# A change to a kernel

A Trainium2 kernel in raw Bass. Each change is traced through the code before it is run; then its result is given, and at the end why.

## The inputs

From the reference program:

~~~python
D_MODEL = 1024
BATCH = 1
SEQ = 256
DEPTH = 1
D_CONV = D_MODEL
CONV_WIDTH = 31
N_HEADS = 8
HEAD_DIM = 64
V_DIM = 2 * HEAD_DIM
ROT_DIM = HEAD_DIM // 4
ROPE_THETA = 500000.0
Q_BLOCK = 128
QK_W = N_HEADS * 2 * HEAD_DIM
V_W = N_HEADS * V_DIM
N_EXPERTS = 32
TOP_K = 4
D_FF = D_MODEL
SWIGLU_ALPHA = 1.702
SWIGLU_LIMIT = 7.0
EPS = 1e-6
IN_COLS = 2 * D_CONV + 2 * QK_W + V_W + 2 * D_MODEL
kernel_name = 'hybrid_conformer_diffattn_moe_block'
_drawn_inputs = setup_inputs
def setup_inputs(seed: int = 0) -> dict:
    key = jax.random.key(seed)
    ks = jax.random.split(key, 32)
    f32 = jnp.float32
    L = DEPTH
    def nrm(k, shape, scale):
        return jax.random.normal(k, shape, f32) * scale
    return {
        'x': nrm(ks[0], (BATCH, SEQ, D_MODEL), 1.0),
        'c': nrm(ks[1], (BATCH, D_MODEL), 1.0),
        'positions': (jnp.arange(SEQ, dtype=jnp.int32)[None, :]
                      + jax.random.randint(ks[2], (BATCH, 1), 0, 1024, dtype=jnp.int32)),
        'w_ada': nrm(ks[3], (L, D_MODEL, 6 * D_MODEL), 0.5 * D_MODEL ** -0.5),
        'b_ada': nrm(ks[4], (L, 6 * D_MODEL), 0.02),
        'norm1_g': 1.0 + nrm(ks[5], (L, D_MODEL), 0.1),
        'w_in': nrm(ks[6], (L, D_MODEL, IN_COLS), D_MODEL ** -0.5),
        'conv_w': nrm(ks[7], (L, CONV_WIDTH, D_CONV), CONV_WIDTH ** -0.5),
        'conv_b': nrm(ks[8], (L, D_CONV), 0.02),
        'conv_ln_g': 1.0 + nrm(ks[9], (L, D_CONV), 0.1),
        'conv_ln_b': nrm(ks[10], (L, D_CONV), 0.02),
        'w_conv_out': nrm(ks[11], (L, D_CONV, D_MODEL), D_CONV ** -0.5),
        'b_conv_out': nrm(ks[12], (L, D_MODEL), 0.02),
        'q_norm_g': 1.0 + nrm(ks[13], (L, HEAD_DIM), 0.1),
        'k_norm_g': 1.0 + nrm(ks[14], (L, HEAD_DIM), 0.1),
        'lambda_q1': nrm(ks[15], (L, HEAD_DIM), 0.1),
        'lambda_k1': nrm(ks[16], (L, HEAD_DIM), 0.1),
        'lambda_q2': nrm(ks[17], (L, HEAD_DIM), 0.1),
        'lambda_k2': nrm(ks[18], (L, HEAD_DIM), 0.1),
        'subln_g': 1.0 + nrm(ks[19], (L, V_DIM), 0.1),
        'w_attn_out': nrm(ks[20], (L, V_W, D_MODEL), V_W ** -0.5),
        'b_gate': nrm(ks[21], (L, 2 * D_MODEL), 0.02),
        'w_o': nrm(ks[22], (L, D_MODEL, D_MODEL), D_MODEL ** -0.5),
        'norm2_g': 1.0 + nrm(ks[23], (L, D_MODEL), 0.1),
        'w_router': nrm(ks[24], (L, D_MODEL, N_EXPERTS), D_MODEL ** -0.5),
        'b_router': nrm(ks[25], (L, N_EXPERTS), 0.01),
        'w_up': nrm(ks[26], (L, N_EXPERTS, D_MODEL, 2 * D_FF), D_MODEL ** -0.5),
        'b_up': nrm(ks[27], (L, N_EXPERTS, 2 * D_FF), 0.02),
        'w_down': nrm(ks[28], (L, N_EXPERTS, D_FF, D_MODEL), D_FF ** -0.5),
        'b_down': nrm(ks[29], (L, N_EXPERTS, D_MODEL), 0.02),
    }
def setup_inputs(seed=0):
    import zlib
    import numpy as np
    out = dict(_drawn_inputs(seed))
    spreads = {}
    factors = {'conv_b': 6.231,
     'conv_ln_g': 3.539,
     'conv_ln_b': 8.0,
     'b_conv_out': 6.887,
     'q_norm_g': 4.637,
     'k_norm_g': 5.349,
     'lambda_q1': 6.327,
     'lambda_k1': 8.0,
     'lambda_q2': 6.476,
     'lambda_k2': 8.0,
     'subln_g': 2.964,
     'b_gate': 8.0,
     'b_router': 4.571,
     'b_up': 8.0,
     'b_down': 8.0}
    for name, (base, spread) in spreads.items():
        noise = np.random.default_rng([zlib.crc32(name.encode()), seed]).standard_normal(out[name].shape)
        drawn = base * np.exp(spread * noise) if base else spread * noise
        out[name] = __import__('jax').numpy.asarray(drawn.astype(out[name].dtype))
    for name, factor in factors.items():
        out[name] = (out[name] * factor).astype(out[name].dtype)
    return out
~~~

## The kernel

This version passes the check below. Parts that the changes do not touch are left out, as marked.

~~~python
from contextlib import ExitStack
import concourse.bass as bass
from concourse import mybir
F32 = mybir.dt.float32
BF16 = mybir.dt.bfloat16
I32 = mybir.dt.int32
U32 = mybir.dt.uint32
ALU = mybir.AluOpType
ACT = mybir.ActivationFunctionType
AX = mybir.AxisListType.X
P = 128
T = 256
TT = T // P
D = 1024
KD = D // P
NB = 512
HEADS = 8
HD = 64
VD = 128
ROT = 16
HALF = ROT // 2
THETA = 500000.0
TAPS = 31
PAD = TAPS - 1
EXPERTS = 32
TOPK = 4
SLOTS = 64
UCOLS = 64
EPS = 1e-6
PARTS = 5
MEAN_AT, VAR_AT = 2, 4
ALPHA = 1.702
LIMIT = 7.0
LAM_INIT = 0.2
SUBLN = 1.0 - LAM_INIT
BLOCKF = KD * NB
RING = 6
NSLOT = 12
SLOTF = 2 * D
SPARE = 3
MASKED = -1e30
UNROUTED = -4096.0
TWO_PI = 6.283185307179586
TWO_PI_HI = 6.28125
TWO_PI_MID = 0.0019350051879882812
TWO_PI_LO = 3.0199159819567e-07
ROUND = 12582912.0
PI_F = 3.1415925
def build(nc, x, c, positions, w_ada, b_ada, norm1_g, w_in, conv_w, conv_b, conv_ln_g, conv_ln_b,
# ... lines 50 to 52 left out
    with ctx:
        def sb(name, shape, dt=F32):
            return ctx.enter_context(nc.sbuf_tensor(name, shape, dt))
        def sem(name):
            return ctx.enter_context(nc.semaphore(name))
        W = sb("weights", [P, RING * BLOCKF + SPARE * SLOTF])
        x_tok = sb("x_tok", [P, TT, D])
# ... lines 60 to 67 left out
        h1, q_tok = buf_c, buf_c
        oT = buf_c[:, :, :].rearrange("p a b -> p (a b)").rearrange("p (k t) -> p k t", k=KD)
        h1T, mixT = buf_d, buf_d
# ... lines 71 to 79 left out
        early = W[:, RING * BLOCKF:RING * BLOCKF + 4 * D]
        ada_bias = early[:, 0:3 * NB].rearrange("p (g n) -> p g n", g=3)
        g1_rows = early[:, 3 * NB:4 * NB]
        convw_rows = early[0:TAPS, 4 * NB:6 * NB]
        col_rows = early[0:32, 6 * NB:6 * NB + P]
# ... lines 85 to 113 left out
        modrow = modrow2[:, 0, :]
# ... lines 115 to 118 left out
        rowsel = sb("rowsel", [P, 4, P])
        ident = sb("ident", [P, P])
# ... lines 121 to 123 left out
        ones = sb("ones", [P, P])
# ... lines 125 to 127 left out
        c_act = sb("c_act", [P, KD, 32])
        convw = sb("convw", [P, KD, 32])
        cols = sb("cols", [P, 32])
# ... lines 131 to 136 left out
        rstd = sb("rstd", [P, 16])
# ... lines 138 to 167 left out
        PS = [ctx.enter_context(nc.psum_tensor(f"bank{i}", [P, NB], F32)) for i in range(8)]
        UP = [PS[0], PS[1]]
        DOWN, TR = PS[2], PS[3]
        Y = [[PS[4], PS[5]], [PS[6], PS[7]]]
        blk_full = [sem(f"blk_full{i}") for i in range(RING)]
        w_full = [sem(f"w_full{i}") for i in range(NSLOT)]
        w_free = sem("w_free")
        in_c, in_x, in_rows, in_cols, in_small, in_bias, in_norm2, in_moe, in_rowsb, in_eb, in_rows2 = (
            sem(n) for n in ("in_c", "in_x", "in_rows", "in_cols", "in_small", "in_bias", "in_norm2", "in_moe", "in_rowsb",
                             "in_eb", "in_rows2"))
        made = sem("constants_made")
        zeroed = sem("bias_rows_zeroed")
        c_ready, ada_done, modrow_ready, bc_done, h1_scaled = (
            sem(n) for n in ("c_ready", "ada_done", "modrow_ready", "bc_done", "h1_scaled"))
        h1_ready, colsT_done, cols_ready = (
            sem(n) for n in ("h1_ready", "colsT_done", "cols_ready"))
        bank_full = [sem(f"bank_full{i}") for i in range(4)]
        bank_free = [sem(f"bank_free{i}") for i in range(4)]
# ... lines 186 to 210 left out
        out_left, out_right, stored, u_step = sem("out_left"), sem("out_right"), sem("stored"), sem("u_step")
        def block_of(w, col):
            return w[0, :, col:col + NB].rearrange("(k p) n -> p k n", p=P)
        def ada_block(col):
            return w_ada[0, :, col:col + NB].rearrange("(p k) n -> p k n", k=KD)
        ADA_FIRST = (2, 3, 0, 1)
        blocks = [ada_block(NB * i) for i in ADA_FIRST]
# ... lines 218 to 220 left out
        ADA0 = [len(blocks), 0]
        blocks += [ada_block(NB * i) for i in range(4, 8)]
        QK0 = len(blocks)
        blocks += [block_of(w_in, NB * i) for i in range(4, 8)]
        ADA0[1] = len(blocks)
        blocks += [ada_block(NB * i) for i in range(8, 12)]
# ... lines 227 to 236 left out
        SHIFT = (RING - len(blocks)) % RING
        def place(n):
            return (n + SHIFT) % RING
        def blk(n):
            return W[:, place(n) * BLOCKF:(place(n) + 1) * BLOCKF].rearrange("p (k n) -> p k n", k=KD)
        loads_before = [sum(place(m) == place(n) for m in range(n + 1)) for n in range(len(blocks))]
        used = {}
        def used_by(n, use):
            used[n] = (bank_full[use % 4], use // 4 + 1)
        def wslot(i, spare=0):
            start = slice(i * SLOTF, (i + 1) * SLOTF)
            if i < SPARE:
                start = bass.ds(spare + i * SLOTF, SLOTF)
            return W[:, start].rearrange("p (k n) -> p k n", k=2)
        order = [("h1T", i) for i in range(4)] + [("conv", i) for i in range(8)]
# ... lines 252 to 266 left out
        use_of = {what: n for n, what in enumerate(order)}
        HT_USE = use_of["h1T", 0]
        CONV_USE = use_of["conv", 0]
        QK_USE = use_of["qk", 0]
        V_USE = use_of["v", 0]
        QKT_USE = use_of["qkT", 0]
        ADA_USE = [use_of["ada", 0], use_of["ada", 1]]
        YC_USE = [use_of["y_conv", i] for i in range(4)]
        OT_USE = use_of["oT", 0]
        YA_USE = use_of["y_attn", 0]
        MT_USE = use_of["mixT", 0]
        WO_USE = use_of["w_o", 0]
        H2T_USE = [use_of["h2T", i] for i in range(4)]
        LG_USE = [use_of["logits", i] for i in range(TT)]
        RT_USE = use_of["routing", 0]
        TOT_USE = use_of["totals", 0]
        CNT_USE = use_of["counts", 0]
        END_USE = use_of["ends", 0]
        UN_USE = use_of["units", 0]
        MEAN_USE, VAR_USE = use_of["mean", 0], use_of["var", 0]
        def gate_use(h):
            return use_of["gate", h]
        def aT_use(h):
            return use_of["aT", h]
        def o_use(h):
            return use_of["o", h]
        for i in range(4):
            used[i] = (ada_done, i + 1)
# ... lines 295 to 297 left out
            for gi in range(2):
                used[ADA0[gi] + i] = (ada_done, 4 + 3 * gi + i + 1)
# ... lines 300 to 305 left out
        def bank(use):
            return PS[use % 4]
        def full(eng, use):
            eng.wait_ge(bank_full[use % 4], use // 4 + 1)
        def fill(pe, use):
            if use >= 4:
                pe.wait_ge(bank_free[use % 4], use // 4)
        block = ctx.enter_context(nc.Block())
        @block.sync
        def _(sp):
            sp.dma_start(cT[:], c.rearrange("b (p k) -> p (b k)", k=KD)).then_inc(in_c, 16)
            sp.dma_start(ada_bias[:, 0, :],
                         b_ada[0:1, 0:4 * NB].rearrange("o (g n) -> g o n", g=4).to_broadcast([4, 32, NB])).then_inc(in_rows, 16)
            sp.dma_start(g1_rows[64:128, :],
                         norm1_g[0:1, :].rearrange("o (g n) -> g o n", g=2).to_broadcast([2, 32, NB])).then_inc(in_rows, 16)
            for n, src in enumerate(blocks):
                if n == 3:
                    sp.dma_start(x_tok[:], x[0].rearrange("(t p) d -> p t d", p=P)).then_inc(in_x, 16)
                if n >= RING:
                    sp.wait_ge(*used[n - RING])
                sp.dma_start(blk(n), src).then_inc(blk_full[place(n)], 16)
            def load_unit(e, wait, spare=0):
                for i in range(NSLOT):
                    wait(i)
                    pair = 2 * P * (i % 4)
                    if i < 8:
                        col = D * (i // 4)
                        src = w_up[0, e, pair:pair + 2 * P, col:col + D]
                    else:
                        src = w_down[0, e, pair:pair + 2 * P, :]
                    if not isinstance(e, int):
                        src = src.rearrange("o a n -> (o a) n")
                    sp.dma_start(wslot(i, spare), src.rearrange("(k p) n -> p k n", p=P)).then_inc(w_full[i], 16)
            load_unit(0, lambda i: sp.wait_ge(*used[len(blocks) - RING + i // 2]))
            sp.wait_ge(units_ready, 1)
            loads = sp.value_load(unit_i[0:1, 3 * UCOLS + 1:3 * UCOLS + 2], min_val=TOPK, max_val=EXPERTS)
            def slot_used(i, landed, before, before_last=None):
                if i < SPARE:
                    if before_last is not None:
                        sp.wait_ge(w_free, before_last * 9 + i + 1)
                    sp.wait_ge(w_full[i], landed)
                elif i % 4 == 3:
                    sp.wait_ge((up_done[0], up_done[1], down_done)[i // 4], before + 1)
                else:
                    sp.wait_ge(w_free, before * 9 + 3 * (i // 4) + i % 4 + 1)
            e1 = sp.value_load(unit_i[0:1, UCOLS + 1:UCOLS + 2], min_val=0, max_val=EXPERTS - 1)
            before1 = sp.value_load(unit_i[0:1, 2 * UCOLS + 1:2 * UCOLS + 2], min_val=0, max_val=46)
            sp.wait_ge(h2_high, TT)
            sp.wait_ge(h2_split, 3 * (TT - 1) + 1)
            load_unit(bass.ds(e1, 1), lambda i: slot_used(i, 16, before1), NSLOT * SLOTF)
            with sp.Fori(2, loads) as n:
                e = sp.value_load(unit_i[0:1, bass.ds(n + UCOLS, 1)], min_val=0, max_val=EXPERTS - 1)
                before = sp.value_load(unit_i[0:1, bass.ds(n + 2 * UCOLS, 1)], min_val=0, max_val=46)
                before_last = sp.value_load(unit_i[0:1, bass.ds(n + (2 * UCOLS - 1), 1)], min_val=0, max_val=46)
                spare = sp.value_load(load_spare[0:1, bass.ds(n, 1)], min_val=0, max_val=NSLOT * SLOTF)
                landed = sp.value_load(load_landed[0:1, bass.ds(n, 1)], min_val=16, max_val=16 * EXPERTS)
                load_unit(bass.ds(e, 1), lambda i: slot_used(i, landed, before, before_last), spare)
            for tt in range(TT):
                for i, part_ready in enumerate((out_left, out_right)):
                    cs = slice(NB * i, NB * i + NB)
                    sp.wait_ge(part_ready, tt + 1)
                    sp.dma_start(out[0, tt * P:(tt + 1) * P, cs], x_tok[:, tt, cs]).then_inc(stored, 16)
            sp.wait_ge(stored, 16 * 2 * TT)
        @block.gpsimd
        def _(pool):
            g = nc.gpsimd
            n = 0
            def step(ins):
                nonlocal n
                n += 1
                ins.then_inc(made, 1)
                pool.wait_ge(made, n)
            step(g.memset(ones[:], 1.0))
            step(g.memset(rowsel[:], 0.0))
            for gi in range(4):
                step(g.affine_select(out=rowsel[:, gi, :], in_=ones[:], pattern=[[0, P]], base=-32 * gi,
                                     channel_multiplier=1, compare_op=ALU.is_equal, fill=0.0))
# ... lines 383 to 413 left out
            def part(ins, sem_, n):
                ins.then_inc(sem_, 1)
                pool.wait_ge(sem_, n)
            def parts(dst, src, rest, sem_, n):
                part(g.tensor_copy(dst[0:96, :], src[0:96, :]), sem_, n + 1)
                part(g.tensor_tensor(rest[0:96, :], src[0:96, :], dst[0:96, :], ALU.subtract), sem_, n + 2)
                for q in (1, 2):
                    rows = slice(32 * q, 32 * q + 32)
                    part(g.tensor_copy(dst[rows, :], rest[rows, :]), sem_, n + 2 + q)
                part(g.tensor_tensor(dst[64:96, :], rest[64:96, :], dst[64:96, :], ALU.subtract), sem_, n + PARTS)
# ... lines 424 to 427 left out
            for gi in range(4):
                for q in range(4):
                    pool.dma_start(modb[32 * q:32 * q + 32, gi // 2:4:2, NB * (gi % 2):NB * (gi % 2) + NB],
                                   modrow2[32 * gi:32 * gi + 32, :, :]).then_inc(mod_ready, 16)
            for i in range(4):
                pool.wait_ge(bank_full[(OT_USE + i) % 4], (OT_USE + i) // 4 + 1)
            for piece in range(3):
                src = b_up[0, :, D * piece:D * piece + D] if piece < 2 else b_down[0]
                dst = ebias[:, D * piece:D * piece + D]
                for q in range(3):
                    pool.dma_start(ebias_f[32 * q:32 * q + 32, :], src).then_inc(in_eb, 16)
                pool.wait_ge(in_eb, 48 * (piece + 1))
                parts(dst, ebias_f, ebias_r, ebias_ready, PARTS * piece)
# ... lines 441 to 449 left out
        MADE = 1 + 1 + 4 + 1 + 1 + 1 + 2 + 1 + TT + (1 + 2) + (1 + 3) + 1 + 1 + 1 + HALF + 1
        @block.scalar
        def _(act_e):
            s = nc.scalar
            def load(dst, src, into):
                act_e.dma_start(dst, src).then_inc(into, 16)
            act_e.wait_ge(in_c, 16)
            s.activation(c_sig[:], cT[:], ACT.Sigmoid).then_inc(act_step, 1)
# ... lines 458 to 462 left out
            for i, w in enumerate((lambda_q1, lambda_k1, lambda_q2, lambda_k2)):
# ... lines 464 to 476 left out
            for tt in range(TT):
                s.activation(buf_k[:, tt, :], x_tok[:, tt, :], ACT.Square, accum_out=ssq[:, tt:tt + 1]).then_inc(x_ssq, 1)
            act_e.wait_ge(x_ssq, TT)
            act_e.wait_ge(zeroed, 1)
            s.activation(rstd[:, 0:TT], ssq[:, 0:TT], ACT.Sqrt, scale=1.0 / D, bias=eps[:]).then_inc(x_ssq, 1)
            for i in range(4):
                full(act_e, HT_USE + i)
                s.copy(h1T[:, 4 * (i // 2):4 * (i // 2) + 4, P * (i % 2):P * (i % 2) + P],
                       bank(HT_USE + i)[:, :].rearrange("p (k t) -> p k t", k=4)).then_inc(bank_free[(HT_USE + i) % 4], 1)
# ... lines 486 to 495 left out
            for i in range(8):
# ... lines 497 to 500 left out
                act_e.wait_ge(qk_ready, 2 * i + 1)
                s.activation(qk_ss[:, 1, :], qk_ss[:, 0, :], ACT.Sqrt, scale=1.0 / HD, bias=eps[:]).then_inc(glu_sig, 1)
            act_e.wait_ge(bias_step, PARTS)
            for i in range(4):
                full(act_e, V_USE + i)
                s.copy(v_tok[:, i % 2, NB * (i // 2):NB * (i // 2) + NB], bank(V_USE + i)[:, :]).then_inc(
                    bank_free[(V_USE + i) % 4], 1)
            for i in range(8):
# ... lines 509 to 512 left out
            def attended(h):
                use = aT_use(h)
                full(act_e, use)
                s.copy(aT[:], bank(use)[:, 0:384]).then_inc(bank_free[use % 4], 1)
                use = o_use(h)
                full(act_e, use)
                for tt in range(TT):
                    s.activation(qk_junk[:, P * tt:P * tt + P], bank(use)[:, P * tt:P * tt + P], ACT.Square,
                                 accum_out=ssq[:, tt * 8 + h:tt * 8 + h + 1]).then_inc(o_ready, 1)
# ... lines 522 to 584 left out
            with act_e.Fori(0, count) as u:
                def keep_act(a):
                    act_e.wait_ge(t_done[a], u + 1)
                    s.copy(actT[:, a, :, :], TR[:, T * a:T * a + T].rearrange("p (j s) -> p j s", j=2)).then_inc(
                        actT_ready[a], 1)
# ... lines 590 to 597 left out
                act_e.wait_ge(ct_done, u + 1)
                s.copy(Cmb, TR[:, 0:T]).then_inc(cmb_ready, 1)
            for tt in range(TT):
                act_e.wait_ge(combined, 2 * tt + 2)
                s.copy(x_tok[:, tt, NB:D], Y[tt][1][:, :]).then_inc(out_right, 1)
        @block.vector
        def _(dve):
            v = nc.vector
            n = 0
            def step(ins):
                nonlocal n
                n += 1
                ins.then_inc(dve_step, 1)
                dve.wait_ge(dve_step, n)
            step(v.memset(eps[:], EPS))
            step(v.memset(bias_f, 0.0))
            v.memset(col_rows, 0.0).then_inc(zeroed, 1)
            dve.wait_ge(act_step, 1)
            v.tensor_tensor(c_act[:], c_sig[:].unsqueeze(2).to_broadcast([P, KD, 32]),
                            cT[:].unsqueeze(2).to_broadcast([P, KD, 32]), ALU.mult).then_inc(c_ready, 1)
            dve.wait_ge(in_rows, 16 * 2)
            def first_row(n):
                gi = ADA_FIRST[n]
                rows = slice(32 * gi, 32 * gi + 32)
                dve.wait_ge(ada_done, n + 1)
                ins = v.tensor_tensor(modrow[rows, :], PS[n][rows, :], ada_bias[rows, 0, :], ALU.add)
                if gi >= 2:
                    step(ins)
                    ins = v.scalar_tensor_tensor(modrow[rows, :], modrow[rows, :], 1.0, g1_rows[rows, :], ALU.add, ALU.mult)
                ins.then_inc(modrow_ready, 1)
            for n_row in range(3):
                first_row(n_row)
            dve.wait_ge(x_ssq, TT + 1)
            step(v.reciprocal(rstd[:, 0:TT], rstd[:, 0:TT]))
            halves = [(tt, i) for i in range(2) for tt in range(TT)]
            for tt, i in halves:
                dve.wait_ge(bc_done, i + 1)
                v.scalar_tensor_tensor(h1[:, tt, NB * i:NB * i + NB], x_tok[:, tt, NB * i:NB * i + NB], rstd[:, tt:tt + 1],
                                       PS[6 + i][:, :], ALU.mult, ALU.mult).then_inc(h1_scaled, 1)
            first_row(3)
            for n_half, (tt, i) in enumerate(halves):
                hs = h1[:, tt, NB * i:NB * i + NB]
                dve.wait_ge(bc_done, i + 3)
                dve.wait_ge(h1_scaled, n_half + 1)
                v.tensor_tensor(hs, hs, PS[4 + i][:, :], ALU.add).then_inc(h1_ready, 1)
            dve.wait_ge(colsT_done, 1)
            step(v.tensor_copy(convw[:, :, 0:TAPS], PS[4][:, 0:KD * TAPS].rearrange("p (k w) -> p k w", k=KD)))
            step(v.tensor_copy(cols[:, 0:25], PS[5][:, 0:25]))
            v.tensor_scalar(cols[:, 25:26], cols[:, 24:25], SUBLN, None, ALU.mult).then_inc(cols_ready, 1)
            dve.wait_ge(cols_ready, 1)
            dve.wait_ge(in_small, 16 * 8)
            dve.wait_ge(made, MADE)
            step(v.tensor_copy(pos_f[:], pos_i[:]))
            ang = rope[:, 0, :, :]
# ... lines 652 to 677 left out
            def ada_row(gi):
                use = ADA_USE[gi]
                dve.wait_ge(in_rows2, 64)
                full(dve, use)
                v.tensor_tensor(modrow2[:, gi, :], bank(use)[:, :], ada_bias[:, 1 + gi, :], ALU.add).then_inc(bank_free[use % 4], 1)
            def glu_tile(k):
                use = CONV_USE + k
                dve.wait_ge(glu_sig, k + 1)
                v.tensor_tensor(u_conv[:, k, PAD:PAD + T], bank(use)[:, 0:T], sg_conv[:, k % 2, :],
                                ALU.mult).then_inc(bank_free[use % 4], 1)
# ... lines 688 to 722 left out
            for i in range(8):
# ... lines 724 to 731 left out
                if i == 0:
                    dve.wait_ge(bank_full[3], 1)
                v.tensor_tensor(dst, bank(use)[:, :].rearrange("p (g e) -> p g e", g=8),
                                qk_ss[:, 1, :].unsqueeze(2).to_broadcast([P, 8, HD]), ALU.mult).then_inc(bank_free[use % 4], 1)
                dve.wait_ge(bank_free[use % 4], use // 4 + 1)
                step(v.tensor_tensor(dst, dst, qk_g[:, which, :].unsqueeze(1).to_broadcast([P, 8, HD]), ALU.mult))
# ... lines 738 to 751 left out
            def keep_o(h):
                use = o_use(h)
                if h == 0:
                    full(dve, QKT_USE + 7)
                dve.wait_ge(o_ready, 2 * h + 2)
                v.tensor_copy(o_tok[:, :, VD * h:VD * h + VD],
                              bank(use)[:, 0:2 * VD].rearrange("p (t e) -> p t e", t=2)).then_inc(bank_free[use % 4], 1)
            def swish(k):
                dve.wait_ge(sw_sig, k + 1)
                step(v.tensor_scalar(conv_acc[:, k, :], conv_acc[:, k, :], cols[:, 8 + k:9 + k], cols[:, 16 + k:17 + k],
                                     ALU.mult, ALU.add))
                v.tensor_tensor(conv_acc[:, k, :], conv_acc[:, k, :], u_conv[:, k, 0:T], ALU.mult).then_inc(swish_ready, 1)
# ... lines 764 to 913 left out
            def make_pick(u):
                for tt in range(TT):
                    ins = v.tensor_scalar(pick[:, tt, :], iota_s[:, 0, :], upos[:, tt, bass.ds(u, 1)], None, ALU.is_equal)
                ins.then_inc(pick_ready, 1)
            def make_sel(u):
                v.tensor_copy(sel, onehot[:, bass.ds(u, 1)].to_broadcast([3 * EXPERTS, SLOTS])).then_inc(sel_ready, 1)
# ... lines 920 to 925 left out
            PER_UNIT = 4
            with dve.Fori(0, count) as u:
                def link(ins, k):
                    ins.then_inc(u_step, 1)
                    dve.wait_ge(u_step, u * PER_UNIT + k)
# ... lines 931 to 936 left out
                for a in range(2):
                    dve.wait_ge(up_done[a], u + 1)
                    pairs = UP[a][:, :].rearrange("p (f two) -> p f two", two=2)
                    v.tensor_scalar(glu, pairs[:, :, 0], LIMIT, None, ALU.min).then_inc(glu_ready[a], 1)
                    link(v.tensor_scalar(lin, pairs[:, :, 1], LIMIT, -LIMIT, ALU.min, ALU.max), 2 * a + 1)
                    dve.wait_ge(glu_ready[a], u + 1)
# ... lines 943 to 952 left out
            for tt in range(TT):
                dve.wait_ge(combined, 2 * tt + 1)
                v.tensor_copy(x_tok[:, tt, 0:NB], Y[tt][0][:, :]).then_inc(out_left, 1)
        @block.tensor
        def _(pe):
            t = nc.tensor
            def wait_block(n):
                pe.wait_ge(blk_full[place(n)], 16 * loads_before[n])
            pe.wait_ge(c_ready, 1)
            for n, gi in enumerate(ADA_FIRST):
                rows = slice(32 * gi, 32 * gi + 32)
                wait_block(n)
                for k in range(KD):
                    ins = t.matmul(PS[n][rows, :], c_act[:, k, :], blk(n)[:, k, :], start=(k == 0), stop=(k == KD - 1))
                ins.then_inc(ada_done, 1)
                if n == 0:
                    pe.wait_ge(made, MADE)
                pe.wait_ge(modrow_ready, n + 1)
                t.matmul(PS[4 + gi][:, :], rowsel[rows, gi, :], modrow[rows, :], start=True, stop=True).then_inc(bc_done, 1)
            for i in range(4):
                use = HT_USE + i
                fill(pe, use)
                tt = i % 2
                pe.wait_ge(h1_ready, i + 1)
                for k in range(4):
                    kk = 4 * (i // 2) + k
                    ins = t.transpose(bank(use)[:, P * k:P * k + P], h1[:, tt, P * kk:P * kk + P], ident[:])
                ins.then_inc(bank_full[use % 4], 1)
            pe.wait_ge(in_cols, 16 * 5)
            pe.wait_ge(h1_ready, 4)
            for k in range(KD):
                t.transpose(PS[4][:, TAPS * k:TAPS * k + TAPS], convw_rows[:, P * k:P * k + P], ident[0:TAPS, 0:TAPS])
            t.transpose(PS[5][:, 0:32], col_rows[:, :], ident[0:32, 0:32]).then_inc(colsT_done, 1)
            for i in range(4):
                pe.wait_ge(bank_free[(HT_USE + i) % 4], (HT_USE + i) // 4 + 1)
            for k in range(KD):
                use, n0 = CONV_USE + k, CONV0 + 2 * (k // 4)
                fill(pe, use)
                for half in range(2):
                    if k % 4 == 0:
                        wait_block(n0 + half)
                    for kk in range(KD):
                        ins = t.matmul(bank(use)[:, T * half:T * half + T], blk(n0 + half)[:, kk, P * (k % 4):P * (k % 4) + P],
                                       h1T[:, kk, :], start=(kk == 0), stop=(kk == KD - 1))
                ins.then_inc(bank_full[use % 4], 1)
            def proj(use, lhsT, tt, n, bias=None):
                fill(pe, use)
                if bias is not None:
                    t.matmul(bank(use)[:, :], bsel[:, bias, :], bias_b[:], start=True, stop=False)
                for k in range(KD):
                    ins = t.matmul(bank(use)[:, :], lhsT[:, k, P * tt:P * tt + P], blk(n)[:, k, :],
                                   start=(k == 0 and bias is None), stop=(k == KD - 1))
                ins.then_inc(bank_full[use % 4], 1)
            def ada_rows(gi):
                use = ADA_USE[gi]
                fill(pe, use)
                for i in range(4):
                    wait_block(ADA0[gi] + i)
                for i in range(4):
                    for k in range(KD):
                        ins = t.matmul(bank(use)[32 * i:32 * i + 32, :], c_act[:, k, :], blk(ADA0[gi] + i)[:, k, :],
                                       start=(k == 0), stop=(k == KD - 1))
                    ins.then_inc(*((ada_done, 1) if i < 3 else (bank_full[use % 4], 1)))
            ada_rows(0)
# ... lines 1017 to 1020 left out
            ada_rows(1)
# ... lines 1022 to 1025 left out
            for i in range(8):
# ... lines 1027 to 1029 left out
                col = 2 * (i % 4)
                pe.wait_ge(qk_ready, 16 if i >= 4 else 8)
                for hh in range(2):
                    for tt in range(TT):
                        ins = t.transpose(bank(use)[:, T * hh + P * tt:T * hh + P * tt + P],
                                          src[:, tt, P * (col + hh):P * (col + hh) + P], ident[:])
                ins.then_inc(bank_full[use % 4], 1)
            for i in range(8):
                if i >= 4:
# ... lines 1039 to 1083 left out
            def conv_out(i):
                if i % 2 == 0:
                    wait_block(COUT0 + i // 2)
                proj(YC_USE[i], conv_acc, i % 2, COUT0 + i // 2, 4 + i // 2)
# ... lines 1088 to 1190 left out
            def gather():
                for k in range(KD):
                    for tt in range(TT):
                        for i, part in enumerate(h2_parts):
                            ins = t.matmul(UP[0][:, SLOTS * k:SLOTS * k + SLOTS], part[:, tt, P * k:P * k + P],
                                           pick[:, tt, :], start=(tt == 0 and i == 0), stop=(tt == TT - 1 and i == 2))
                ins.then_inc(gathered, 1)
            def combine(done=None):
                for tt in range(TT):
                    for i in range(2):
                        rows = slice(SLOTS * i, SLOTS * i + SLOTS)
                        ins = t.matmul(Y[tt][i][:, :], Cmb[rows, P * tt:P * tt + P], oe[rows, :], start=False, stop=True,
                                       skip_group_check=True)
                        if done is not None:
                            ins.then_inc(done, 1)
# ... lines 1206 to 1211 left out
                def bias(bank_, col):
                    for i in range(2):
                        t.matmul(bank_[SLOTS * i:SLOTS * i + SLOTS, :], sel, ebias[:, col + NB * i:col + NB * i + NB],
                                 start=True, stop=False)
                def up_chunks(a, chunks, spare_at=0):
                    for k in chunks:
                        slot = 4 * a + k // 2
                        if k % 2 == 0:
                            pe.wait_ge(w_full[slot], landed)
                        for i in range(2):
                            ins = t.matmul(UP[a][SLOTS * i:SLOTS * i + SLOTS, :], xgT[:, k, :],
                                           wslot(slot, spare_at)[:, k % 2, NB * i:NB * i + NB], start=False,
                                           stop=(k == KD - 1))
                        if k % 2 and k < KD - 1:
                            ins.then_inc(w_free, 1)
                    return ins
# ... lines 1228 to 1242 left out
                def transpose_act(a):
                    for j in range(2):
                        ins = t.transpose(TR[:, T * a + P * j:T * a + P * j + P], act[:, a, P * j:P * j + P], ident[:])
                    ins.then_inc(t_done[a], 1)
# ... lines 1247 to 1277 left out
_INS = ['x', 'c', 'positions', 'w_ada', 'b_ada', 'norm1_g', 'w_in', 'conv_w', 'conv_b', 'conv_ln_g', 'conv_ln_b',
        'w_conv_out', 'b_conv_out', 'q_norm_g', 'k_norm_g', 'lambda_q1', 'lambda_k1', 'lambda_q2', 'lambda_k2',
        'subln_g', 'w_attn_out', 'b_gate', 'w_o', 'norm2_g', 'w_router', 'b_router', 'w_up', 'b_up', 'w_down', 'b_down']
def kernel(**inputs):
# ... lines 1282 to 1286 left out
    for name in _INS:
        a = _np.ascontiguousarray(inputs[name])
        arrays[f"in_{name}"] = a
        args.append(nc.dram_tensor(f"in_{name}", a.shape, mybir.dt.from_np(a.dtype), kind="ExternalInput").ap())
    args.append(nc.dram_tensor("out_0", (1, T, D), F32, kind="ExternalOutput").ap())
# ... lines 1292 to 1295 left out
~~~

## The check

Each version is built for the chip and then run in the instruction-level simulator with its race detector on. The run must end, and the outputs must be finite and agree with the reference within bounds. A version can fail by a data race, a semaphore race, a deadlock, NaN or inf, wrong values, a read of memory that it has not written, or a refusal by the build. The simulator fills memory that was never written with NaN and refuses most reads of bytes that still belong to an earlier tile. The race detector takes semaphore waits and drains, with what follows from them, as order. Queue order serves between TensorE's matmuls and transposes, except in the row-tile case below; on another engine it does not order a compute instruction's write after an earlier compute instruction's read, whatever the distance. It also counts as data races, when nothing orders them, two engines on one PSUM bank and 32-partition quadrant, reads included; two matmuls from different row tiles of one tiling mode into one bank and quadrant; and two Pool instructions in which different Q7 cores both read or both write the same 16 partitions, the cores being counted from each operand's start partition. A wait on an engine's compute instruction covers its earlier compute instructions. Most reads of SBUF or PSUM bytes last written under another tensor's name are refused, padding included.

## Change 1, to the kernel above

~~~diff
--- before.py
+++ after.py
@@ -79,9 +79,8 @@
         combT, rankT, routedT = (buf_k[0:EXPERTS, 1, T * i:T * i + T] for i in range(3))
         early = W[:, RING * BLOCKF:RING * BLOCKF + 4 * D]
         ada_bias = early[:, 0:3 * NB].rearrange("p (g n) -> p g n", g=3)
-        g1_rows = early[:, 3 * NB:4 * NB]
         convw_rows = early[0:TAPS, 4 * NB:6 * NB]
-        col_rows = early[0:32, 6 * NB:6 * NB + P]
+        col_rows = early[0:40, 6 * NB:6 * NB + P]
         lam_in = early[:, 3200:3456].rearrange("p (i e) -> p i e", i=4)
         qk_g = early[:, 3456:3584].rearrange("p (i e) -> p i e", i=2)
         rot = early[:, 3584:3840].rearrange("p (i g j) -> p i g j", i=4, g=8)
@@ -116,7 +115,6 @@
         bias_b = sb("bias_b", [96, NB], BF16)
         bsel = sb("bsel", [96, 6, P], BF16)
         ln_std = sb("ln_std", [P, T])
-        rowsel = sb("rowsel", [P, 4, P])
         ident = sb("ident", [P, P])
         identb = sb("identb", [P, P], BF16)
         gate2 = modb[:, 3, 0:NB]
@@ -127,7 +125,8 @@
         c_sig = sb("c_sig", [P, KD])
         c_act = sb("c_act", [P, KD, 32])
         convw = sb("convw", [P, KD, 32])
-        cols = sb("cols", [P, 32])
+        cols = sb("cols", [P, 40])
+        mod1 = sb("mod1", [P, 2, KD])
         lam = sb("lam", [P, 8])
         pos_i = sb("pos_i", [P, TT], I32)
         pos_f = sb("pos_f", [P, TT])
@@ -177,10 +176,8 @@
                              "in_eb", "in_rows2"))
         made = sem("constants_made")
         zeroed = sem("bias_rows_zeroed")
-        c_ready, ada_done, modrow_ready, bc_done, h1_scaled = (
-            sem(n) for n in ("c_ready", "ada_done", "modrow_ready", "bc_done", "h1_scaled"))
-        h1_ready, colsT_done, cols_ready = (
-            sem(n) for n in ("h1_ready", "colsT_done", "cols_ready"))
+        c_ready, ada_done, xT_done = (sem(n) for n in ("c_ready", "ada_done", "xT_done"))
+        xn_ready, h1T_low, h1T_high = (sem(n) for n in ("xn_ready", "h1T_low", "h1T_high"))
         bank_full = [sem(f"bank_full{i}") for i in range(4)]
         bank_free = [sem(f"bank_free{i}") for i in range(4)]
         glu_sig, qk_ready, rope_ready, rope_arg = (sem(n) for n in ("glu_sig", "qk_ready", "rope_ready", "rope_arg"))
@@ -211,19 +208,18 @@
         out_left, out_right, stored, u_step = sem("out_left"), sem("out_right"), sem("stored"), sem("u_step")
         def block_of(w, col):
             return w[0, :, col:col + NB].rearrange("(k p) n -> p k n", p=P)
-        def ada_block(col):
-            return w_ada[0, :, col:col + NB].rearrange("(p k) n -> p k n", k=KD)
-        ADA_FIRST = (2, 3, 0, 1)
-        blocks = [ada_block(NB * i) for i in ADA_FIRST]
+        def ada_block(col, i):
+            return w_ada[0, :, col:col + 4 * NB].rearrange("(p k) n -> p k n", k=KD)[:, 2 * i:2 * i + 2, :]
+        blocks = [ada_block(0, i) for i in range(4)]
         CONV0 = len(blocks)
         for i in (0, 2, 1, 3):
             blocks.append(block_of(w_in, NB * i))
         ADA0 = [len(blocks), 0]
-        blocks += [ada_block(NB * i) for i in range(4, 8)]
+        blocks += [ada_block(4 * NB, i) for i in range(4)]
         QK0 = len(blocks)
         blocks += [block_of(w_in, NB * i) for i in range(4, 8)]
         ADA0[1] = len(blocks)
-        blocks += [ada_block(NB * i) for i in range(8, 12)]
+        blocks += [ada_block(8 * NB, i) for i in range(4)]
         V0 = len(blocks)
         blocks += [block_of(w_in, NB * i) for i in range(8, 10)]
         GATE0 = len(blocks)
@@ -237,8 +233,8 @@
         SHIFT = (RING - len(blocks)) % RING
         def place(n):
             return (n + SHIFT) % RING
-        def blk(n):
-            return W[:, place(n) * BLOCKF:(place(n) + 1) * BLOCKF].rearrange("p (k n) -> p k n", k=KD)
+        def blk(n, k=KD):
+            return W[:, place(n) * BLOCKF:(place(n) + 1) * BLOCKF].rearrange("p (k n) -> p k n", k=k)
         loads_before = [sum(place(m) == place(n) for m in range(n + 1)) for n in range(len(blocks))]
         used = {}
         def used_by(n, use):
@@ -248,7 +244,7 @@
             if i < SPARE:
                 start = bass.ds(spare + i * SLOTF, SLOTF)
             return W[:, start].rearrange("p (k n) -> p k n", k=2)
-        order = [("h1T", i) for i in range(4)] + [("conv", i) for i in range(8)]
+        order = [("mod1", 0), ("mod1T", 0), ("convwT", 0), ("colsT", 0)] + [("conv", i) for i in range(8)]
         order += [("ada", 0)] + [("qk", i) for i in range(8)]
         order += [("ada", 1)] + [("v", i) for i in range(4)] + [("qkT", i) for i in range(8)]
         for h in range(HEADS + 1):
@@ -265,7 +261,7 @@
         order += [("h2T", 0), ("h2T", 1), ("logits", 0), ("h2T", 2), ("h2T", 3), ("logits", 1)]
         order += [(name, 0) for name in ("totals", "counts", "ends", "routing", "units")]
         use_of = {what: n for n, what in enumerate(order)}
-        HT_USE = use_of["h1T", 0]
+        M1_USE, MT1_USE, CWT_USE, CLT_USE = (use_of[n, 0] for n in ("mod1", "mod1T", "convwT", "colsT"))
         CONV_USE = use_of["conv", 0]
         QK_USE = use_of["qk", 0]
         V_USE = use_of["v", 0]
@@ -290,13 +286,15 @@
             return use_of["aT", h]
         def o_use(h):
             return use_of["o", h]
+        used_by(3, M1_USE)
+        for i in range(3):
+            used[i] = (ada_done, i + 1)
+            for gi in range(2):
+                used[ADA0[gi] + i] = (ada_done, 3 + 3 * gi + i + 1)
         for i in range(4):
-            used[i] = (ada_done, i + 1)
             used_by(CONV0 + i, CONV_USE + 3 + 4 * (i // 2))
             used_by(QK0 + i, QK_USE + 2 * i + 1)
             used_by(GATE0 + i, gate_use(2 * i + 1))
-            for gi in range(2):
-                used[ADA0[gi] + i] = (ada_done, 4 + 3 * gi + i + 1)
         for i in range(2):
             used_by(ADA0[i] + 3, ADA_USE[i])
             used_by(V0 + i, V_USE + 2 * i + 1)
@@ -314,16 +312,14 @@
         @block.sync
         def _(sp):
             sp.dma_start(cT[:], c.rearrange("b (p k) -> p (b k)", k=KD)).then_inc(in_c, 16)
-            sp.dma_start(ada_bias[:, 0, :],
-                         b_ada[0:1, 0:4 * NB].rearrange("o (g n) -> g o n", g=4).to_broadcast([4, 32, NB])).then_inc(in_rows, 16)
-            sp.dma_start(g1_rows[64:128, :],
-                         norm1_g[0:1, :].rearrange("o (g n) -> g o n", g=2).to_broadcast([2, 32, NB])).then_inc(in_rows, 16)
             for n, src in enumerate(blocks):
-                if n == 3:
+                if n == 1:
                     sp.dma_start(x_tok[:], x[0].rearrange("(t p) d -> p t d", p=P)).then_inc(in_x, 16)
+                    sp.dma_start(ada_bias[:, 0, :],
+                                 b_ada[0:1, 0:4 * NB].rearrange("o (g n) -> g o n", g=4).to_broadcast([4, 32, NB])).then_inc(in_rows, 16)
                 if n >= RING:
                     sp.wait_ge(*used[n - RING])
-                sp.dma_start(blk(n), src).then_inc(blk_full[place(n)], 16)
+                sp.dma_start(blk(n, src.shape[1]), src).then_inc(blk_full[place(n)], 16)
             def load_unit(e, wait, spare=0):
                 for i in range(NSLOT):
                     wait(i)
@@ -376,10 +372,6 @@
                 ins.then_inc(made, 1)
                 pool.wait_ge(made, n)
             step(g.memset(ones[:], 1.0))
-            step(g.memset(rowsel[:], 0.0))
-            for gi in range(4):
-                step(g.affine_select(out=rowsel[:, gi, :], in_=ones[:], pattern=[[0, P]], base=-32 * gi,
-                                     channel_multiplier=1, compare_op=ALU.is_equal, fill=0.0))
             step(g.affine_select(out=ident[:], in_=ones[:], pattern=[[-1, P]], base=0, channel_multiplier=1,
                                  compare_op=ALU.is_equal, fill=0.0))
             step(g.tensor_copy(identb[:], ident[:]))
@@ -447,7 +439,7 @@
                 if tt == 0:
                     pool.wait_ge(x1_ready, 2 * TT)
                 part(g.tensor_tensor(low, rest, middle, ALU.subtract), h2_split, 3 * tt + 3)
-        MADE = 1 + 1 + 4 + 1 + 1 + 1 + 2 + 1 + TT + (1 + 2) + (1 + 3) + 1 + 1 + 1 + HALF + 1
+        MADE = 1 + 1 + 1 + 1 + 2 + 1 + TT + (1 + 2) + (1 + 3) + 1 + 1 + 1 + HALF + 1
         @block.scalar
         def _(act_e):
             s = nc.scalar
@@ -460,6 +452,7 @@
             for i, w in enumerate((conv_b, conv_ln_g, conv_ln_b)):
                 load(col_rows[8 * i:8 * i + 8, :], w[0].rearrange("(k p) -> k p", p=P), in_cols)
             load(col_rows[24:25, :], subln_g, in_cols)
+            load(col_rows[32:40, :], norm1_g[0].rearrange("(k p) -> k p", p=P), in_cols)
             for i, w in enumerate((lambda_q1, lambda_k1, lambda_q2, lambda_k2)):
                 load(lam_in[:, i, :], w.to_broadcast([P, HD]), in_small)
             for i, w in enumerate((q_norm_g, k_norm_g)):
@@ -479,10 +472,11 @@
             act_e.wait_ge(x_ssq, TT)
             act_e.wait_ge(zeroed, 1)
             s.activation(rstd[:, 0:TT], ssq[:, 0:TT], ACT.Sqrt, scale=1.0 / D, bias=eps[:]).then_inc(x_ssq, 1)
-            for i in range(4):
-                full(act_e, HT_USE + i)
-                s.copy(h1T[:, 4 * (i // 2):4 * (i // 2) + 4, P * (i % 2):P * (i % 2) + P],
-                       bank(HT_USE + i)[:, :].rearrange("p (k t) -> p k t", k=4)).then_inc(bank_free[(HT_USE + i) % 4], 1)
+            act_e.wait_ge(xT_done, 2)
+            act_e.wait_ge(bank_free[MT1_USE % 4], MT1_USE // 4 + 1)
+            for k in range(4):
+                s.activation(h1T[:, k, :], PS[4 + k // 2][:, T * (k % 2):T * (k % 2) + T], ACT.Identity,
+                             scale=mod1[:, 1, k:k + 1], bias=mod1[:, 0, k:k + 1]).then_inc(h1T_low, 1)
             act_e.wait_ge(rope_arg, 1)
             s.activation(rope[:, 6:8, :, :].rearrange("p a t j -> p (a t j)"),
                          rope[:, 4:6, :, :].rearrange("p a t j -> p (a t j)"), ACT.Sin).then_inc(rope_ready, 1)
@@ -615,36 +609,31 @@
             dve.wait_ge(act_step, 1)
             v.tensor_tensor(c_act[:], c_sig[:].unsqueeze(2).to_broadcast([P, KD, 32]),
                             cT[:].unsqueeze(2).to_broadcast([P, KD, 32]), ALU.mult).then_inc(c_ready, 1)
-            dve.wait_ge(in_rows, 16 * 2)
-            def first_row(n):
-                gi = ADA_FIRST[n]
-                rows = slice(32 * gi, 32 * gi + 32)
-                dve.wait_ge(ada_done, n + 1)
-                ins = v.tensor_tensor(modrow[rows, :], PS[n][rows, :], ada_bias[rows, 0, :], ALU.add)
-                if gi >= 2:
-                    step(ins)
-                    ins = v.scalar_tensor_tensor(modrow[rows, :], modrow[rows, :], 1.0, g1_rows[rows, :], ALU.add, ALU.mult)
-                ins.then_inc(modrow_ready, 1)
-            for n_row in range(3):
-                first_row(n_row)
             dve.wait_ge(x_ssq, TT + 1)
             step(v.reciprocal(rstd[:, 0:TT], rstd[:, 0:TT]))
-            halves = [(tt, i) for i in range(2) for tt in range(TT)]
-            for tt, i in halves:
-                dve.wait_ge(bc_done, i + 1)
-                v.scalar_tensor_tensor(h1[:, tt, NB * i:NB * i + NB], x_tok[:, tt, NB * i:NB * i + NB], rstd[:, tt:tt + 1],
-                                       PS[6 + i][:, :], ALU.mult, ALU.mult).then_inc(h1_scaled, 1)
-            first_row(3)
-            for n_half, (tt, i) in enumerate(halves):
-                hs = h1[:, tt, NB * i:NB * i + NB]
-                dve.wait_ge(bc_done, i + 3)
-                dve.wait_ge(h1_scaled, n_half + 1)
-                v.tensor_tensor(hs, hs, PS[4 + i][:, :], ALU.add).then_inc(h1_ready, 1)
-            dve.wait_ge(colsT_done, 1)
-            step(v.tensor_copy(convw[:, :, 0:TAPS], PS[4][:, 0:KD * TAPS].rearrange("p (k w) -> p k w", k=KD)))
-            step(v.tensor_copy(cols[:, 0:25], PS[5][:, 0:25]))
-            v.tensor_scalar(cols[:, 25:26], cols[:, 24:25], SUBLN, None, ALU.mult).then_inc(cols_ready, 1)
-            dve.wait_ge(cols_ready, 1)
+            for tt in range(TT):
+                v.tensor_scalar(h1[:, tt, :], x_tok[:, tt, :], rstd[:, tt:tt + 1], None, ALU.mult).then_inc(xn_ready, 1)
+            full(dve, CWT_USE)
+            v.tensor_copy(convw[:, :, 0:TAPS], bank(CWT_USE)[:, 0:KD * TAPS].rearrange("p (k w) -> p k w", k=KD)).then_inc(
+                bank_free[CWT_USE % 4], 1)
+            full(dve, CLT_USE)
+            step(v.tensor_copy(cols[:], bank(CLT_USE)[:, 0:40]))
+            v.tensor_scalar(cols[:, 25:26], cols[:, 24:25], SUBLN, None, ALU.mult).then_inc(bank_free[CLT_USE % 4], 1)
+            dve.wait_ge(in_rows, 16)
+            full(dve, M1_USE)
+            v.tensor_tensor(modrow, bank(M1_USE)[:, :], ada_bias[:, 0, :], ALU.add).then_inc(bank_free[M1_USE % 4], 1)
+            full(dve, MT1_USE)
+            mod1T = bank(MT1_USE)[:, :].rearrange("p (j i r) -> p i j r", j=4, i=4)
+            halves = mod1[:, :, :].rearrange("p s (i j) -> p s i j", i=2)
+            step(v.tensor_copy(halves[:, 0, :, :], mod1T[:, 0:2, :, 0]))
+            v.scalar_tensor_tensor(halves[:, 1, :, :], mod1T[:, 2:4, :, 0], 1.0,
+                                   cols[:, 32:40].rearrange("p (i j) -> p i j", i=2), ALU.add, ALU.mult).then_inc(
+                                       bank_free[MT1_USE % 4], 1)
+            dve.wait_ge(bank_free[MT1_USE % 4], MT1_USE // 4 + 1)
+            dve.wait_ge(xT_done, 4)
+            for k in range(4, KD):
+                v.tensor_scalar(h1T[:, k, :], PS[4 + k // 2][:, T * (k % 2):T * (k % 2) + T], mod1[:, 1, k:k + 1],
+                                mod1[:, 0, k:k + 1], ALU.mult, ALU.add).then_inc(h1T_high, 1)
             dve.wait_ge(in_small, 16 * 8)
             dve.wait_ge(made, MADE)
             step(v.tensor_copy(pos_f[:], pos_i[:]))
@@ -729,8 +718,6 @@
                                 op=ALU.add).then_inc(qk_ready, 1)
                 dve.wait_ge(glu_sig, KD + 2 * i + 2)
                 step(v.reciprocal(qk_ss[:, 1, :], qk_ss[:, 1, :]))
-                if i == 0:
-                    dve.wait_ge(bank_full[3], 1)
                 v.tensor_tensor(dst, bank(use)[:, :].rearrange("p (g e) -> p g e", g=8),
                                 qk_ss[:, 1, :].unsqueeze(2).to_broadcast([P, 8, HD]), ALU.mult).then_inc(bank_free[use % 4], 1)
                 dve.wait_ge(bank_free[use % 4], use // 4 + 1)
@@ -958,33 +945,35 @@
             t = nc.tensor
             def wait_block(n):
                 pe.wait_ge(blk_full[place(n)], 16 * loads_before[n])
+            def ada_rows(use, n0, i):
+                wait_block(n0 + i)
+                for k in (2 * i, 2 * i + 1):
+                    for gi in range(4):
+                        ins = t.matmul(bank(use)[32 * gi:32 * gi + 32, :], c_act[:, k, :], blk(n0 + i, 2)[:, k % 2, NB * gi:NB * gi + NB],
+                                       start=(k == 0), stop=(k == KD - 1))
+                ins.then_inc(*((ada_done, 1) if i < 3 else (bank_full[use % 4], 1)))
             pe.wait_ge(c_ready, 1)
-            for n, gi in enumerate(ADA_FIRST):
-                rows = slice(32 * gi, 32 * gi + 32)
-                wait_block(n)
-                for k in range(KD):
-                    ins = t.matmul(PS[n][rows, :], c_act[:, k, :], blk(n)[:, k, :], start=(k == 0), stop=(k == KD - 1))
-                ins.then_inc(ada_done, 1)
-                if n == 0:
-                    pe.wait_ge(made, MADE)
-                pe.wait_ge(modrow_ready, n + 1)
-                t.matmul(PS[4 + gi][:, :], rowsel[rows, gi, :], modrow[rows, :], start=True, stop=True).then_inc(bc_done, 1)
-            for i in range(4):
-                use = HT_USE + i
-                fill(pe, use)
-                tt = i % 2
-                pe.wait_ge(h1_ready, i + 1)
-                for k in range(4):
-                    kk = 4 * (i // 2) + k
-                    ins = t.transpose(bank(use)[:, P * k:P * k + P], h1[:, tt, P * kk:P * kk + P], ident[:])
-                ins.then_inc(bank_full[use % 4], 1)
-            pe.wait_ge(in_cols, 16 * 5)
-            pe.wait_ge(h1_ready, 4)
+            for i in range(3):
+                ada_rows(M1_USE, 0, i)
+            pe.wait_ge(made, MADE)
+            pe.wait_ge(in_cols, 16 * 6)
             for k in range(KD):
-                t.transpose(PS[4][:, TAPS * k:TAPS * k + TAPS], convw_rows[:, P * k:P * k + P], ident[0:TAPS, 0:TAPS])
-            t.transpose(PS[5][:, 0:32], col_rows[:, :], ident[0:32, 0:32]).then_inc(colsT_done, 1)
-            for i in range(4):
-                pe.wait_ge(bank_free[(HT_USE + i) % 4], (HT_USE + i) // 4 + 1)
+                ins = t.transpose(bank(CWT_USE)[:, TAPS * k:TAPS * k + TAPS], convw_rows[:, P * k:P * k + P], ident[0:TAPS, 0:TAPS])
+            ins.then_inc(bank_full[CWT_USE % 4], 1)
+            t.transpose(bank(CLT_USE)[:, 0:40], col_rows[:, :], ident[0:40, 0:40]).then_inc(bank_full[CLT_USE % 4], 1)
+            pe.wait_ge(xn_ready, TT)
+            for k in range(KD):
+                for tt in range(TT):
+                    ins = t.transpose(PS[4 + k // 2][:, T * (k % 2) + P * tt:T * (k % 2) + P * tt + P], h1[:, tt, P * k:P * k + P], ident[:])
+                if k % 2:
+                    ins.then_inc(xT_done, 1)
+            ada_rows(M1_USE, 0, 3)
+            pe.wait_ge(bank_free[M1_USE % 4], M1_USE // 4 + 1)
+            for j in range(4):
+                ins = t.transpose(bank(MT1_USE)[:, P * j:P * j + P], modrow[:, P * j:P * j + P], ident[:])
+            ins.then_inc(bank_full[MT1_USE % 4], 1)
+            pe.wait_ge(h1T_low, 4)
+            pe.wait_ge(h1T_high, 4)
             for k in range(KD):
                 use, n0 = CONV_USE + k, CONV0 + 2 * (k // 4)
                 fill(pe, use)
@@ -1003,22 +992,16 @@
                     ins = t.matmul(bank(use)[:, :], lhsT[:, k, P * tt:P * tt + P], blk(n)[:, k, :],
                                    start=(k == 0 and bias is None), stop=(k == KD - 1))
                 ins.then_inc(bank_full[use % 4], 1)
-            def ada_rows(gi):
-                use = ADA_USE[gi]
-                fill(pe, use)
-                for i in range(4):
-                    wait_block(ADA0[gi] + i)
-                for i in range(4):
-                    for k in range(KD):
-                        ins = t.matmul(bank(use)[32 * i:32 * i + 32, :], c_act[:, k, :], blk(ADA0[gi] + i)[:, k, :],
-                                       start=(k == 0), stop=(k == KD - 1))
-                    ins.then_inc(*((ada_done, 1) if i < 3 else (bank_full[use % 4], 1)))
-            ada_rows(0)
+            fill(pe, ADA_USE[0])
+            for i in range(4):
+                ada_rows(ADA_USE[0], ADA0[0], i)
             for i in range(8):
                 if i % 2 == 0:
                     wait_block(QK0 + i // 2)
                 proj(QK_USE + i, h1T, i % 2, QK0 + i // 2)
-            ada_rows(1)
+            fill(pe, ADA_USE[1])
+            for i in range(4):
+                ada_rows(ADA_USE[1], ADA0[1], i)
             for i in range(4):
                 if i % 2 == 0:
                     wait_block(V0 + i // 2)
~~~

### Trace

**Step 1. Hunks in order.**
- `g1_rows` goes, and `col_rows` grows to 40 partitions of `W` columns 3072..3199 past `RING * BLOCKF`.
- `rowsel` goes, `cols` becomes [P, 40], and `mod1` [P, 2, 8] is new.
- Semaphores: `modrow_ready, bc_done, h1_scaled, h1_ready, colsT_done, cols_ready` go; `xT_done, xn_ready, h1T_low, h1T_high` come.
- `ada_block(col, i)` now takes two k slices by 2048 columns; `blk(n, k)` takes a k count.
- Uses 0..3 are renamed `mod1, mod1T, convwT, colsT`; the `used` entries are rewritten.
- SP: `g1_rows` load gone, `x_tok` and `ada_bias` loads moved to n == 1.
- Pool: five rowsel steps gone, `MADE` reduced.
- ACT: one load more on `in_cols`; the h1T copies become four `Identity` activations from PS[4], PS[5].
- DVE: row and halves code replaced by x·rstd, column copies, mod1 and four h1T writes from PS[6], PS[7]. The `bank_full[3]` wait in the qk loop goes.
- PE: new `ada_rows`, transposes and waits.

**Step 2. Do the new ada blocks hold the right numbers?** The source is `"(p k) n -> p k n"` with `[:, 2 * i:2 * i + 2, :]`, so [128, 2, 2048], which is 4096 floats, equal to `BLOCKF`. `blk(n, src.shape[1])` views the slot as k=2, n=2048. `block_of` sources give 8, the old view. PE for i=0 uses k=0,1; i=1 uses 2,3; i=3 uses 6,7. `blk(n0 + i, 2)[:, k % 2, NB * gi:NB * gi + NB]` picks the same slice. `cT` is also `(p k)`. Each output is 512 columns, one bank.

**Step 3. Do the interleaved accumulation groups disturb each other?** Four groups are open in bank 0, on rows 32·gi. `start=(k == 0)` clears the bank's bits only on the written quadrant, as the Trainium skill's page on PSUM states, and each group has its own quadrant. K is 128 for all, so no differing row tiles. Between i=2 and i=3 the PE writes banks 2, 3 and 4..7, never bank 0. No other engine touches bank 0 before `full(dve, M1_USE)`, which the i=3 matmul raises. The split group survives.

**Step 4. Block reuse.** `used[0..2]` = `ada_done` 1, 2, 3; `used[3]` = bank_full[0] ≥ 1. Then gi=0 gives 4, 5, 6 and gi=1 gives 7, 8, 9. The PE increments three times per group: 3, 6, 9. `used_by(ADA0[i] + 3, ADA_USE[i])` stays. Block 3 is among the first six, loaded without a wait; block 8 waits `used[2]`, block 9 waits `used[3]`. The PE reaches both producers first.

**Step 5. Bank counts for uses 0..3.** bank_full[2], [3], [0], [1] each rise once. bank_free: [2] by the convw copy, [3] by the column-25 scaling, [0] by the modrow add, [1] by the scale write. Conv use 4 asks bank_free[0] ≥ 1, use 7 asks bank_free[3] ≥ 1, use 8 asks [0] ≥ 2. Totals are as before. The [3] increment sits on an instruction after the bank read, but that read was a `step`, already waited for. Second increments follow conv matmuls, which need `h1T_low` and `h1T_high`, so the waits for 1 on ACT, DVE and PE are met by one increment each.

**Step 6. Constants.** Old `MADE` starts 1+1+4+1+1+1+2+1; removing the memset (1) and the four selects gives 1+1+1+1+2+1, as written. PE waits for it before using `ident`. `in_cols`: five loads plus norm1_g give six, and PE waits 16·6. `in_rows` has one DMA left of the two the old wait of 32 counted, and DVE waits 16.

**Step 7. Column rows.** `v.memset(col_rows, 0.0)` now zeroes rows 0..39, so rows 25..31 are written. The wait between this memset and the loads is in lines left out (458 to 462), but the new load sits after the old ones into the same tensor and on the same queue, behind whatever wait they have. Columns 3072..3199 end where `lam_in` starts, 3200. The transpose takes [40,128] with `ident[0:40, 0:40]` and writes [128,40]; `cols` takes all 40, then column 25 is rewritten after the step.

**Step 8. Can x·rstd be read early?** ACT raises `x_ssq` to 3, DVE waits TT+1=3, the reciprocal is a `step`, then two writes to `h1` raise `xn_ready` to 2. PE waits 2. `x_tok` is covered through ACT's squares. The transposes put k=0,1 in PS[4], up to 6,7 in PS[7]; `xT_done` rises at k=1,3,5,7. ACT waits 2 for PS[4] and PS[5]; DVE waits 4 for PS[6] and PS[7]. While ACT reads 4 and 5, PE may write 6 and 7, different banks; ACT and DVE never share a bank.

**Step 9. mod1 mapping.** PE waits bank_free[0] ≥ 1, then transposes modrow into bank 1: column 128j + 32i + r. `"p (j i r) -> p i j r"` at r=0 yields ada column 512i + 128j + p. Chunk k = 4i+j for i=0,1 is the shift; i=2,3 the scale, matching the old gi ≥ 2 rows that took 1+ and g. `cols[:, 32+k]` is norm1_g[128k+p], split likewise. For k=5: i=1, j=1, column 640+p, right. The `scalar_tensor_tensor` has one PSUM input; shapes are [128,2,4] on all three. The copy is a step; the scale write is waited for through bank_free[1] by both ACT and DVE. ACT's scale and bias are [P,1] fp32 operands, as the skill's ScalarE page allows. The result is x·rstd·g·(1+scale)+shift, the old formula.

**Step 10. What did the removed `bank_full[3]` wait protect?** `q_tok` and `h1` are both `buf_c`; it ordered q writes after the PE's last read of h1. Now those reads end with `xT_done` = 4, and DVE executes `dve.wait_ge(xT_done, 4)` long before the qk loop. Closed by that line. The later write of `modrow2[:, 0, :]` follows `full(dve, ADA_USE[0])`, behind the modrow transposes.

**Step 11. Later users of PS[4..7], convw and cols.** PE waits both h1T counts of 4 before conv, so the banks are drained. convw and column 25 have no own step, but later DVE `step` waits cover them. Other engines' readers are in left-out lines; the DVE work before `glu_tile` contains such steps. Whether a left-out line still names a removed semaphore cannot be seen.

**Step 12. Is there a cycle?** PE: ada 0..2, made, in_cols, transposes, xn, ada 3, mod1T. DVE: xn, convw, cols, modrow, mod1, h1T high. ACT: rstd, h1T low, then rope, whose `rope_arg` follows DVE's h1T. Each wait looks back to something issued earlier in the other queue. SBUF use shrinks by nearly 2 KiB.

**Step 13. Weighing.** No fault was found. The riskiest new access is the q write over `buf_c` without its old wait, closed by `dve.wait_ge(xT_done, 4)`; next is the bank 0 group split around other transposes, closed by separate quadrants and banks. The remaining doubt lies in unseen lines. The forecast is that the version should pass.

Verdict before the run: it passes the check (chance of passing: 88 in 100).

### Result

The version passed the check. It also gave the right result on a Trainium2 chip.

## Why change 1 passed

A near version deadlocked:

~~~text
DeadlockException: Deadlock detected!
simulate(): machine quiescent with 42 timeline(s) still parked — deadlock:
  core 0 I-1021: parked on SemWait { wait: SyncWait { sync_type: semaphore, id: 149, ant_name: Some("glu_sig"), wait_mode: sem_ge_imm, wait_value: Some(2), wait_reg: None }, receive_overhead_ns: 7 }
  core 0 I-2227: parked on SemWait { wait: SyncWait { sync_type: semaphore, id: 146, ant_name: Some("bank_free1"), wait_mode: sem_ge_imm, wait_value: Some(1), wait_reg: None }, receive_overhead_ns: 29 }
[cut]
~~~

From that version to this one:

~~~diff
--- before.py
+++ after.py
@@ -177,8 +177,6 @@
         made = sem("constants_made")
         zeroed = sem("bias_rows_zeroed")
-        c_ready, ada_done, modrow_ready, mod1_ready, xT_done = (
-            sem(n) for n in ("c_ready", "ada_done", "modrow_ready", "mod1_ready", "xT_done"))
-        xn_ready, h1T_low, h1T_high, cols_ready = (
-            sem(n) for n in ("xn_ready", "h1T_low", "h1T_high", "cols_ready"))
+        c_ready, ada_done, xT_done = (sem(n) for n in ("c_ready", "ada_done", "xT_done"))
+        xn_ready, h1T_low, h1T_high = (sem(n) for n in ("xn_ready", "h1T_low", "h1T_high"))
         bank_full = [sem(f"bank_full{i}") for i in range(4)]
         bank_free = [sem(f"bank_free{i}") for i in range(4)]
@@ -476,5 +474,5 @@
             s.activation(rstd[:, 0:TT], ssq[:, 0:TT], ACT.Sqrt, scale=1.0 / D, bias=eps[:]).then_inc(x_ssq, 1)
             act_e.wait_ge(xT_done, 2)
-            act_e.wait_ge(mod1_ready, 2)
+            act_e.wait_ge(bank_free[MT1_USE % 4], MT1_USE // 4 + 1)
             for k in range(4):
                 s.activation(h1T[:, k, :], PS[4 + k // 2][:, T * (k % 2):T * (k % 2) + T], ACT.Identity,
@@ -628,8 +626,9 @@
             mod1T = bank(MT1_USE)[:, :].rearrange("p (j i r) -> p i j r", j=4, i=4)
             halves = mod1[:, :, :].rearrange("p s (i j) -> p s i j", i=2)
-            v.tensor_copy(halves[:, 0, :, :], mod1T[:, 0:2, :, 0]).then_inc(mod1_ready, 1)
+            step(v.tensor_copy(halves[:, 0, :, :], mod1T[:, 0:2, :, 0]))
             v.scalar_tensor_tensor(halves[:, 1, :, :], mod1T[:, 2:4, :, 0], 1.0,
-                                   cols[:, 32:40].rearrange("p (i j) -> p i j", i=2), ALU.add, ALU.mult).then_inc(mod1_ready, 1)
-            dve.wait_ge(mod1_ready, 2)
+                                   cols[:, 32:40].rearrange("p (i j) -> p i j", i=2), ALU.add, ALU.mult).then_inc(
+                                       bank_free[MT1_USE % 4], 1)
+            dve.wait_ge(bank_free[MT1_USE % 4], MT1_USE // 4 + 1)
             dve.wait_ge(xT_done, 4)
             for k in range(4, KD):
~~~

Use 1 of the rotating banks (`MT1_USE`, bank 1) must be released on `bank_free[1]`, because conv use 5 (k = 1) begins with `fill(pe, use)`, which waits `bank_free[1]` for 5 // 4 = 1. The count is set by the code's own `fill` rule.

The scale write is DVE's last read of that bank, and in the passing version it carries `.then_inc(bank_free[MT1_USE % 4], 1)`. ACT and DVE wait on the same increment before using `mod1`. The preceding shift copy is a `step`, so both halves of `mod1` are ready. Bank 1's next increment can come only from use 5, after PE has passed `h1T_low` and `h1T_high`, so it cannot stand in for this one.

The near version put both increments on `mod1_ready`. `mod1` was safely handed over, but nothing released bank 1. The message shows I-2227 parked on `bank_free1` for 1, likely PE's fill for use 5. I-1021, parked on `glu_sig` for 2, is likely DVE's `glu_tile(1)`, starved because that conv tile was never made.

The separate increments of `bank_free[0]`, `[2]` and `[3]` stand on the modrow add, the convw copy and the column-25 scaling.

The trace in hindsight. The forecast was right. Step 5 decided it: it listed one increment for each of the four banks, `[1] by the scale write`, against the conv fills. It named uses 4, 7 and 8 but not use 5, the one that the near version starved. The count it gave still covers use 5. Step 9 tied the same increment to the readiness of `mod1`, and step 12 found no cycle. One sentence of step 8 is false, without harm: PE cannot write PS[6] and PS[7] while ACT reads PS[4] and PS[5]. ACT also waits for the mod1 increment on `bank_free[1]`, which follows the modrow transposes that PE issues after all the x·rstd transposes. The other steps hold. Steps 7 and 11 rested partly on left-out lines: the wait before the column loads, possible uses of removed semaphores, and readers of `convw` and `cols`. The pass settles these for the simulator; the chip run gave the right result as well.

When a bank of a counted rotation gets a new reader, check that its last read, or a later compute instruction of the same engine, increments that bank's own free semaphore as well as telling the consumers of the data, and compare the count with the next fill of that bank.
